# A change to a kernel

A Trainium2 kernel in raw Bass. Each change is traced through the code before it is run; then its result is given, and at the end why.

## The inputs

From the reference program:

~~~python
D_MODEL = 1024
BATCH = 1
SEQ = 512
DEPTH = 1
GRID_W = 64
D_MIX = D_MODEL
EPS = 1e-6
CONV_W = 256
CONV_K = 3
NA_HEADS = 4
NA_DH = 64
NA_W = NA_HEADS * NA_DH
NA_KH = 8
NA_KW = 16
GDN_HEADS = 4
GDN_DK = 128
GDN_DV = 128
GDN_W = GDN_HEADS * GDN_DV
GDN_CONV_K = 3
GDN_CHUNK = 64
GDN_QKV = 2 * GDN_HEADS * GDN_DK + GDN_W
IN_SPLITS = (CONV_W, CONV_W, CONV_W, NA_W, NA_W, NA_W, GDN_QKV, GDN_W, 2 * GDN_HEADS, 2 * GDN_HEADS)
D_IN = 3 * CONV_W + 3 * NA_W + GDN_QKV + GDN_W + 4 * GDN_HEADS
N_GROUPS = 4
EXPERTS_PER_GROUP = 8
N_EXPERTS = N_GROUPS * EXPERTS_PER_GROUP
TOP_K = 2
D_EXPERT = 512
MOE_BLOCK = 256
CHUNK = 64
GM_BLOCK = 128
GM_GROUP_DIM = 128
GM_WIDTH = D_MODEL
GM_GROUPS = GM_WIDTH // GM_GROUP_DIM
HG_DK = 128
HG_DV = 128
HG_HEADS = D_MODEL // 128
HG_KWIDTH = HG_HEADS * HG_DK
HG_WIDTH = HG_HEADS * HG_DV
HG_CHUNK = 16
D_FF = -((-8 * D_MODEL) // (3 * 256)) * 256
PLE_DIM = 256
ALPHA = (2.0 * DEPTH) ** 0.25
BETA = (8.0 * DEPTH) ** -0.25
def setup_inputs(seed=0):
    out = dict(first_inputs(seed))
    for name, value in second_inputs(seed + 1).items():
        if name != "x":
            out[name + "_2"] = value
    for name, value in third_inputs(seed + 2).items():
        if name != "x":
            out[name + "_3"] = value
    return out
def setup_inputs(seed=0):
    import zlib
    import numpy as np
    out = dict(_drawn_inputs(seed))
    spreads = {}
    factors = {'gdn_norm_w': 2.909,
     'router_group_b': 4.058,
     'router_expert_b': 3.47,
     'post_norm1_3': 8.0,
     'conv_b_3': 2.783,
     'conv_ln_g_3': 2.692,
     'conv_b_out_3': 2.743,
     'lambda_q1_3': 8.0,
     'lambda_k1_3': 6.316,
     'head_norm_3': 3.004,
     'pre_norm2_3': 2.756}
    for name, (base, spread) in spreads.items():
        noise = np.random.default_rng([zlib.crc32(name.encode()), seed]).standard_normal(out[name].shape)
        drawn = base * np.exp(spread * noise) if base else spread * noise
        out[name] = __import__('jax').numpy.asarray(drawn.astype(out[name].dtype))
    for name, factor in factors.items():
        out[name] = (out[name] * factor).astype(out[name].dtype)
    return out
~~~

## The kernel

This version passes the check below. Parts that the changes do not touch are left out, as marked.

~~~python
from contextlib import ExitStack
import concourse.bass as bass
from concourse import mybir
ALU = mybir.AluOpType
ACT = mybir.ActivationFunctionType
AX_X = mybir.AxisListType.X
F32 = mybir.dt.float32
R = mybir.dt.float32r
I32 = mybir.dt.int32
U32 = mybir.dt.uint32
P = 128
T = 512
TT = T // P
D = 1024
KD = D // P
# ... lines 16 to 18 left out
NA_H, NA_DH, GRID, NA_ROWS = 4, 64, 64, 8
RPB_H, RPB_W = 15, 31
GH, GD, GC = 4, 128, 64
GN = T // GC
N_EXP, D_EXP, EPG, N_GRP = 32, 512, 8, 4
CAP = 64
N_UNEVEN = 4
N_SPILL = (2 * T - N_EXP) // CAP
N_BLK = N_EXP + N_SPILL + 1
N_PAIR = N_BLK // 2
# ... lines 29 to 61 left out
CHAINS = {
# ... lines 63 to 78 left out
    "vector_a": (("small_set", 1), ("ada_summed_up", 1), ("ada_ready", 1), ("gdn_conved", 12), ("gate_t", 1), ("gate_g", 1), ("gate_done", 2), ("bias_ready", 8), ("y_conv", 2), ("na_scored", 8), ("ada_rest", 1), ("l2_done", 8),
                 ("g_diff", 8), ("scan_state", 14), ("gdn_sum", 4),
                 ("route_sub", 1), ("route_diff", 1), ("route_oh", 1), ("route_place", 1),
                 ("route_done", 1), ("x_moe", 8), ("lb_diff", 2), ("spatial", 4),
# ... lines 83 to 97 left out
def plan(w):
# ... lines 99 to 108 left out
    def cols(c0, n, step=512):
# ... lines 110 to 165 left out
    slot, places, held, loads = 0, RING, [None] * RING, [0] * RING
# ... lines 167 to 169 left out
    for i, g in enumerate(order):
# ... lines 171 to 177 left out
        loads[slot] += 1
        g.index, g.slot, g.load, g.held = i, slot, loads[slot], held[slot]
# ... lines 180 to 186 left out
RING = 4
def build(nc, w, out):
    L, order = plan(w)
    ctx = ExitStack()
    with ctx:
        sems = {}
        def sem(name):
            if name not in sems:
                sems[name] = ctx.enter_context(nc.semaphore(name))
            return sems[name]
        def signal(name):
            return sem(CHAIN_OF[name][0])
        def seen(name, value):
            chain, base = CHAIN_OF[name]
            return sem(chain), base + value
# ... lines 202 to 216 left out
        def parts(ap):
            for at, n, twin in twins[ap.tensor.name]:
                if at <= ap.offset < at + n:
                    return bass.AP(tensor=twin, offset=ap.offset - at, ap=[[n, P]] + [list(d) for d in ap.ap[1:]])
# ... lines 221 to 223 left out
        x = overlaid("x", [P, KD, T], [KD])
        h = overlaid("h", [P, KD, T], [KD])
        A = overlaid("A", [P, 48, T], [48 - PARTS_FROM], PARTS_FROM)
# ... lines 227 to 234 left out
        tok_rows = dram("tok_rows", [T, D])
# ... lines 236 to 241 left out
        def spread(ap, n, at=1):
            dims = [list(d) for d in ap.ap]
            return bass.AP(tensor=ap.tensor, offset=ap.offset, ap=dims[:at] + [[0, n]] + dims[at:])
# ... lines 245 to 255 left out
            def step(ins):
                eng.wait_ge(sem(name), then(ins, name))
            return step
        def weights_here(pe, g):
            pe.wait_ge(sem(f"ring_loaded{g.slot}"), 16 * g.load)
# ... lines 261 to 265 left out
        def project(pe, gs, rhs, first=None):
            for g in gs:
                weights_here(pe, g)
                for m in range(g.tiles):
                    tile = g.first_tile + m
                    bank_free(pe, tile)
                    for k in range(g.kt):
                        if first and g is gs[0] and m == 0:
                            first(k)
# ... lines 275 to 284 left out
        def project_deep(pe, gs, rhs):
            at, k_at = 0, 0
            for g in gs:
                last = g.tiles > 0
                weights_here(pe, g)
                first_tile = g.first_tile
                for m in range(4):
                    if k_at == 0:
                        bank_free(pe, first_tile + m)
                    for k in range(g.kt):
                        mm = pe.matmul(bank[(first_tile + m) % 4][:], ring_tile(g)[:, k, m * P:(m + 1) * P],
                                       rhs(k_at + k), start=(k_at + k == 0), stop=(last and k == g.kt - 1))
                    if last:
                        mm.then_inc(sem("tile_ready"), 1)
                if not last:
                    mm.then_inc(sem("partial_ready"), 1)
                k_at = 0 if last else k_at + g.kt
        class Slice:
            def __init__(self, g, m=None, k0=None):
                self.g, self.m, self.k0 = g, m, k0
                self.first = not m and not k0
# ... lines 306 to 337 left out
        def split_high(act, s, high, rhs=None, rhs_high=None):
            if s.before:
                act.wait_ge(sem(s.before.free[0]), s.before.free[1])
            if s.first:
                act.wait_ge(sem(f"ring_loaded{s.g.slot}"), 16 * s.g.load)
# ... lines 343 to 355 left out
        def project_begin(pe, slices, high, r_high, r_low, ready, first):
# ... lines 357 to 366 left out
            for i, s in enumerate(slices):
                tile, w_high = s.g.first_tile + s.m, s.shaped(high(s.q % 2))
                for k in range(s.g.kt):
                    if i == 0:
                        first(k)
# ... lines 372 to 374 left out
        def project_split(pe, slices, high, r_high, r_low, first=None, between=None, behind=None):
            for i, s in enumerate(slices):
# ... lines 377 to 380 left out
                for k in range(g.kt):
                    if i == 0 and first:
                        first(k)
# ... lines 384 to 390 left out
        def project_tokens_split(pe, slices, high, l_high, l_low, first):
            for i, s in enumerate(slices):
# ... lines 393 to 395 left out
                for t in range(TT):
# ... lines 397 to 399 left out
                    for k in range(2):
                        if g is slices[0].g and t == 0:
                            first(s.k0 + k)
# ... lines 403 to 409 left out
        def project_deep_split(pe, slices, high, r_high, r_low, start=True):
            for s in slices:
# ... lines 412 to 414 left out
                for m in range(4):
# ... lines 416 to 418 left out
                    for k in range(2):
                        t = slice(k * T, (k + 1) * T)
# ... lines 421 to 432 left out
        def read_tile(eng, tile, first=False):
            eng.wait_ge(sem("tile_ready"), tile + 1)
            if first and tile:
# ... lines 436 to 505 left out
        def norm_dve(dve, n, src, rstd, gain, dst, xc=None, ready=(), between=None,
                     centre=None, last=None, also=None):
# ... lines 508 to 520 left out
            if last:
                last()
# ... lines 523 to 531 left out
        W = lambda i: A[:, i, :]
# ... lines 533 to 544 left out
        def bias_loads(sp):
            for half in range(2):
                dst = bias[64 * half:64 * half + 64, :, 64 * half:64 * half + RPB_H * GRID]
                sp.dma_start(dst, w["na_bias"]).then_inc(sem("bias_in"), 16)
# ... lines 549 to 574 left out
        def ada_sum(dve, g, cond, step, ks=range(KD)):
            t = ring_tile(g)
            for k in ks:
                if k == 0:
                    dve.wait_ge(sem(f"ring_loaded{g.slot}"), 16 * g.load)
# ... lines 580 to 599 left out
        def ada_act(act, g, first=False):
            b = read_tile(act, g.first_tile, first)
# ... lines 602 to 619 left out
        late_high = lambda s: lambda slot: ring[:, 3, 2 * T * slot:2 * T * (slot + 1)]
# ... lines 621 to 698 left out
        def in_act(act):
# ... lines 700 to 707 left out
            for j, tile in enumerate(gdn_tiles):
                split(j + 4)
                if j == 9:
                    act.wait_ge(sem(f"ring_loaded{ab_in.slot}"), 16 * ab_in.load)
# ... lines 712 to 748 left out
        def conv3(dve, step, dst, src, taps):
            step(dve.tensor_scalar(dst, src, taps(1), None, ALU.mult))
            step(dve.scalar_tensor_tensor(dst[:, 1:T], src[:, 0:T - 1], taps(0), dst[:, 1:T], ALU.mult, ALU.add))
            return dve.scalar_tensor_tensor(dst[:, 0:T - 1], src[:, 1:T], taps(2), dst[:, 0:T - 1], ALU.mult, ALU.add)
# ... lines 753 to 804 left out
        probs2_t = lambda v, s: ring[:, 3, (2 * (v % 2) + s) * T:(2 * (v % 2) + s + 1) * T]
# ... lines 806 to 846 left out
        def na_dve(dve):
# ... lines 848 to 855 left out
            for v, (i, q) in enumerate(na_pairs):
# ... lines 857 to 860 left out
                for s in range(2):
                    ins = dve.scalar_tensor_tensor(na_biased(v)[:, s, :], score_bank(v, s)[:], NA_DH ** -0.5,
                                                   bias[:, 2 * i + s, at:at + T], ALU.mult, ALU.add)
# ... lines 864 to 907 left out
        def scratch(d, i):
# ... lines 909 to 912 left out
            return ring[:, 2 + d, i * T:(i + 1) * T]
# ... lines 914 to 955 left out
        def gdn_softplus_act(act):
            sp = tmp[:, 32:64]
            act.wait_ge(sem("rows_in"), 16)
            act.wait_ge(*seen("gate_t", 1))
            step = ordered(act, "gate_act")
            step(act.activation(sp, tmp[:, 0:32], ACT.Abs))
            step(act.activation(sp, sp, ACT.Exp, scale=-1.0))
            act.activation(sp, sp, ACT.Ln, bias=one).then_inc(signal("gate_softplus"), 1)
# ... lines 964 to 1267 left out
        out_high = lambda slot: ring[:, 3, (3 + 2 * slot) * T:(5 + 2 * slot) * T]
        MIXED = (0, 1, 2, 3, 12, 13, 14, 15)
        mixed_high = lambda k: ring[:, 2, (3 + k) * T:(4 + k) * T] if k < 4 else Hn(k)
# ... lines 1271 to 1305 left out
                    mixed_low(3 + j)
            mixed_low(7)
        def gdn_out_act(act):
            for j in range(GH):
                act.wait_ge(*seen("gdn_sum", j + 1))
                act.activation(W(16 + j), W(12 + j), ACT.Square).then_inc(signal("gdn_squared"), 1)
            act.preload_act_table(ACT.Ln)
            for j in range(GH):
                act.wait_ge(*seen("gdn_summed", j + 1))
                act.activation(W(20 + j), bank[4 + j][:], ACT.Ln, bias=eps, scale=1.0 / GD)\
                    .then_inc(sem("gdn_logged"), 1)
            act.wait_ge(sem("gdn_logged"), GH)
            for j in range(GH):
                act.activation(W(20 + j), W(20 + j), ACT.Exp, scale=-0.5).then_inc(signal("gdn_std"), 1)
            for j in range(GH):
                act.wait_ge(*seen("y_gdn", j + 1))
                high_of(act, mixed_high(4 + j), W(12 + j)).then_inc(sem("mixed_high"), 1)
        def gdn_out_pe(pe):
            pe.wait_ge(*seen("scan_out", 2 * GN))
            for j in range(GH):
                pe.wait_ge(*seen("gdn_squared", j + 1))
                pe.matmul(bank[4 + j][:], sq("ones"), W(16 + j), start=True, stop=True).then_inc(signal("gdn_summed"), 1)
        def out_pe(pe):
            project_split(pe, out_slices, out_high, mixed_high, lambda k: W(MIXED[k]),
                          first=lambda k: pe.wait_ge(sem("mixed_split"), k + 1),
                          behind=lambda k: norm_sum(pe, "n2", k, TMP))
            norm_sum(pe, "n2", KD - 1, TMP)
        def out_act(act):
            for j in range(KD):
                if j + 2 < len(out_slices):
                    split_high(act, out_slices[j + 2], out_high)
                act.wait_ge(sem("tile_read"), L["out"][0].first_tile + j + 1)
                norm_square(act, "n2", j, X(j), TMP)
        def add_gated(dve, gs, gate, n):
            for j, tile in enumerate(tiles_of(*gs)):
                if j + 2 < len(out_slices):
                    split_low(dve, out_slices[j + 2], out_high)
                b = read_tile(dve, tile, j == 0)
                dve.scalar_tensor_tensor(X(j), b[:], gate(j), X(j), ALU.mult, ALU.add)\
                    .then_inc(sem("tile_read"), 1)
        route_w = A[:, 32, 0:288].rearrange("p (k n) -> p k n", k=KD)
        grp8 = A[:, 33, 0:32]
        gmax8 = A[:, 33, 32:64]
        gidx8 = A[:, 33, 64:96].bitcast(U32)
        emax8 = A[:, 33, 96:128]
        eidx8 = A[:, 33, 128:160].bitcast(U32)
        gsel = A[:, 33, 160:176]
        gneg = A[:, 33, 176:192]
        gexp = A[:, 33, 192:208]
        gtop = A[:, 33, 208:212]
        gid = A[:, 33, 212:216]
        eid = A[:, 33, 216:224]
        r1 = A[:, 33, 224:228]
        r2 = A[:, 33, 228:232]
        gates = A[:, 33, 232:240]
        rank = A[:, 33, 240:248]
        over = A[:, 33, 248:256]
        slot_of = A[:, 33, 256:264]
        pos = A[:, 33, 264:272]
        up_to = A[:, 33, 272:280]
        tok_id = A[:, 33, 296:300]
        n_spill = A[:, 33, 304:336]
        spill_end = A[:, 33, 336:368]
        spill_start = A[:, 33, 368:400]
        by_rank = lambda i: A[:, 37, 32 * i:32 * i + 32]
        r_bonus, r_key, r_order, r_light, r_fold, r_extra, r_off, r_over, r_place = (by_rank(i) for i in range(9))
        of_expert = A[:, 37, 288:384]
        step64 = A[:, 37, 384:392]
        step128 = A[:, 37, 392:417]
        up128 = A[:, 38, 0:P]
        of_token = A[:, 38, P:P + 24]
        wide = A[:, 22:24, :].rearrange("p a n -> p (a n)")
        reached = A[:, 38, 160:360]
        n_pairs = A[:, 33, 400:408]
        pairs_i = A[0:1, 33, 416:417].bitcast(I32)
        logits = A[:, 34, 0:144]
        el = A[:, 34, 144:272]
        ohs = A[:, 34, 272:400]
        ohs_before = A[:, 32, 288:448]
        table_f = A[:, 34, 400:448]
        table_i = A[0:1, 34, 448:496].bitcast(I32)
        oh = A[:, 35, 0:256]
        prod = A[:, 35, 256:512]
        slot_tok = A[:, 36, 0:N_PAIR].bitcast(U32)
        slot_cur = A[:, 36, 64:66].bitcast(U32)
        slot_pairs = A[:, 36, 128:128 + 2 * N_PAIR]
        slot_now = A[:, 36, 192:194]
        on_pos = lambda i: A[:, 42 + i // 4, (i % 4) * P:(i % 4 + 1) * P]
        on_both = lambda i: A[:, 40:42, i * 32:i * 32 + N_PAIR]
        logit_rows = A[0:36, 39, :]
        def tokens_pe(pe):
            pe.wait_ge(sem("route_in"), 32)
            for k in range(KD):
                pe.wait_ge(*norm_at("n2", "out", k + 1))
                mm = pe.matmul(bank[5][0:36, :], route_w[:, k, :], Hn(k), start=(k == 0), stop=(k == KD - 1))
            mm.then_inc(sem("logit_rows"), 1)
            for i in range(2 * TT):
                if i == 1:
                    pe.wait_ge(sem("logit_rows_here"), 1)
                    for t in range(TT):
                        mm = pe.transpose(bank[4][:, 36 * t:36 * t + 36], logit_rows[:, t * P:(t + 1) * P],
                                          sq("ident")[0:36, 0:36])
                    mm.then_inc(sem("logits_here"), 1)
                if i >= 2:
                    pe.wait_ge(sem("tok_rows_ready"), i - 1)
                for k in range(4):
                    kk = 4 * (i % 2) + k
                    mm = pe.transpose(bank[6 + i % 2][:, k * P:(k + 1) * P], Hn(kk)[:, (i // 2) * P:(i // 2 + 1) * P],
                                      sq("ident"))
                mm.then_inc(signal("tok_turned"), 1)
            pe.wait_ge(*seen("route_oh", 1))
            pe.matmul(bank[4][:, 0:160], sq("ones"), ohs_before, start=True, stop=False)
            mm = pe.matmul(bank[4][:, 0:128], sq("before"), ohs, start=False, stop=True)
            mm.then_inc(signal("route_cum"), 1)
            pe.wait_ge(*seen("route_place", 1))
            for i in range(2 * TT):
                mm = pe.matmul(bank[5][:, 0:2 * N_PAIR], on_pos(i), on_both(i), start=(i == 0), stop=(i == 2 * TT - 1))
            mm.then_inc(signal("slot_tokens"), 1)
        def tokens_act(act):
            act.wait_ge(*seen("y_gdn", GH))
            rw = A[:, 32, 0:288].rearrange("p (k n) -> p k n", k=KD)
            act.dma_start(rw[:, :, 0:4], w["router_group_w"].rearrange("(k p) n -> p k n", p=P))\
                .then_inc(sem("route_in"), 16)
            act.dma_start(rw[:, :, 4:36], w["router_expert_w"].rearrange("(k p) n -> p k n", p=P))\
                .then_inc(sem("route_in"), 16)
        def tokens_act2(act):
            act.wait_ge(sem("logit_rows"), 1)
            act.activation(logit_rows, bank[5][0:36, :], ACT.Copy).then_inc(sem("logit_rows_here"), 1)
            for i in range(2 * TT):
                if i == 5:
                    act.wait_ge(*seen("route_sub", 1))
                    act.activation(gexp, gexp, ACT.Exp).then_inc(signal("route_exp"), 1)
                act.wait_ge(*seen("tok_turned", i + 1))
                act.activation(W(i), bank[6 + i % 2][:], ACT.Copy).then_inc(sem("tok_rows_ready"), 1)
            act.wait_ge(sem("tok_rows_ready"), 2 * TT)
            act.dma_start(tok_rows.rearrange("(t p) n -> p t n", p=P),
                          A[:, 0:8, :].rearrange("p (t a) n -> p t (a n)", t=TT)).then_inc(sem("tok_out"), 16)
            act.wait_ge(*seen("route_diff", 1))
            act.activation(r1, r1, ACT.Exp).then_inc(signal("route_exp"), 1)
        def route_dve(dve):
            step = ordered(dve, "route_dve")
            iota = square_iota
            dve.tensor_scalar(step64, iota[:, 0:8], float(CAP), None, ALU.mult)
            dve.tensor_scalar(step128, iota[:, 0:N_PAIR + 1], float(P), None, ALU.mult)
            dve.tensor_scalar(up128, iota, float(P), None, ALU.subtract)
            step(dve.tensor_scalar(r_bonus, iota[:, 0:32], -1.0, None, ALU.mult))
            for i, far in enumerate((1.0, -1.0)):
                dve.memset(r_bonus[:, i:i + 1], far * 2.0 ** 20)
            for t in range(TT):
                step(dve.tensor_scalar(tok_id[:, t:t + 1], part_id[:, 0:1], float(P * t), None, ALU.add))
# ... lines 1456 to 1481 left out
                step(dve.max_index(eidx8[:, s8], emax8[:, s8], el[:, 32 * t:32 * t + 32]))
            step(dve.tensor_copy(eid.rearrange("p (t n) -> p t n", t=TT), t4(eidx8)[:, :, 0:2]))
            dve.tensor_tensor(r1, t4(emax8)[:, :, 1], t4(emax8)[:, :, 0], ALU.subtract).then_inc(signal("route_diff"), 1)
            e32 = lambda ap: ap.rearrange("p (s n) -> p s n", n=32)
            step(dve.tensor_tensor(e32(oh), spread(iota[:, 0:32], 8), spread(eid, 32, at=2), ALU.is_equal))
            ohk = oh.rearrange("p (t k n) -> p t k n", t=TT, k=2)
            step(dve.tensor_tensor(t4(ohs), ohk[:, :, 0, :], ohk[:, :, 1, :], ALU.add))
            ob = lambda t: ohs_before[:, 32 * t:32 * t + 32]
            oc = lambda t: ohs[:, 32 * t:32 * t + 32]
            dve.memset(ob(0), 0.0)
            step(dve.tensor_copy(ob(1), oc(0)))
            for t in range(2, TT):
                step(dve.tensor_tensor(ob(t), ob(t - 1), oc(t - 1), ALU.add))
            dve.tensor_tensor(ob(TT), ob(TT - 1), oc(TT - 1), ALU.add).then_inc(signal("route_oh"), 1)
            dve.wait_ge(*seen("route_exp", 2))
            step(dve.tensor_scalar(r2, r1, 1.0, None, ALU.add))
            step(dve.reciprocal(r2, r2))
            step(dve.tensor_tensor(gates[:, 0:4], r2, gtop, ALU.mult))
            step(dve.tensor_tensor(gates[:, 4:8], gates[:, 0:4], r1, ALU.mult))
            dve.wait_ge(*seen("route_cum", 1))
            pk = prod.rearrange("p (t k n) -> p t k n", t=TT, k=2)
            for k in range(2):
                step(dve.tensor_tensor(pk[:, :, k, :], ohk[:, :, k, :], t4(bank[4][:, 0:128]), ALU.mult))
            step(dve.tensor_reduce(rank, e32(prod), AX_X, ALU.add))
            cnt = bank[4][:, 128:160]
            step(dve.scalar_tensor_tensor(r_key, cnt, 32.0, r_bonus, ALU.mult, ALU.add))
            step(dve.tensor_tensor(e32(wide), spread(r_key, 32), spread(r_key, 32, at=2), ALU.is_gt))
            step(dve.tensor_reduce(r_order, e32(wide), AX_X, ALU.add))
            step(dve.tensor_scalar(r_light, r_order, 15.5, None, ALU.is_gt))
            step(dve.tensor_scalar(r_fold, r_order, -1.0, 15.5, ALU.mult, ALU.add))
            step(dve.scalar_tensor_tensor(r_fold, r_order, 15.5, r_fold, ALU.subtract, ALU.max))
            step(dve.tensor_scalar(r_extra, r_fold, 15.0 - N_UNEVEN, CAP / 2.0, ALU.is_gt, ALU.mult))
            step(dve.scalar_tensor_tensor(r_extra, r_fold, 15.0, r_extra, ALU.is_lt, ALU.mult))
            step(dve.scalar_tensor_tensor(r_off, r_extra, float(CAP), r_light, ALU.add, ALU.mult))
            step(dve.scalar_tensor_tensor(r_over, r_light, 2.0 * CAP, r_extra, ALU.mult, ALU.add))
            base, away, above = (of_expert[:, 32 * i:32 * i + 32] for i in range(3))
            step(dve.scalar_tensor_tensor(above, r_off, -2.0, r_over, ALU.mult, ALU.add))
            step(dve.scalar_tensor_tensor(base, r_fold, -float(P), r_off, ALU.mult, ALU.add))
            step(dve.scalar_tensor_tensor(r_over, cnt, float(CAP), above, ALU.subtract, ALU.subtract))
            step(dve.tensor_tensor(prod.rearrange("p (e n) -> p e n", n=8), spread(r_over, 8, at=2), spread(step64, 32),
                                   ALU.is_gt))
            step(dve.tensor_reduce(n_spill, prod.rearrange("p (e n) -> p e n", n=8), AX_X, ALU.add))
            step(dve.tensor_tensor_scan(spill_end, sq("ones")[:, 0:32], n_spill, 0.0, ALU.mult, ALU.add))
            step(dve.tensor_tensor(spill_start, spill_end, n_spill, ALU.subtract))
            step(dve.scalar_tensor_tensor(away, spill_start, float(CAP), above, ALU.mult, ALU.subtract))
            step(dve.tensor_tensor(away, away, base, ALU.subtract))
            each = wide[:, 0:768].rearrange("p (s a n) -> p s a n", s=8, a=3)
            step(dve.tensor_tensor(each, spread(e32(oh), 3, at=2),
                                   spread(of_expert.rearrange("p (a n) -> p a n", a=3), 8), ALU.mult))
            got = of_token.rearrange("p (s a) -> p s a", s=8)
            step(dve.tensor_reduce(got, each, AX_X, ALU.add))
            step(dve.scalar_tensor_tensor(over, rank, float(CAP), got[:, :, 2], ALU.subtract, ALU.is_ge))
            step(dve.tensor_tensor(over, over, got[:, :, 1], ALU.mult))
            step(dve.scalar_tensor_tensor(slot_of, rank, 15.5 * P, got[:, :, 0], ALU.add, ALU.add))
            step(dve.tensor_tensor(slot_of, slot_of, over, ALU.add))
            reach = reached.rearrange("p (s n) -> p s n", s=8)
            step(dve.tensor_tensor(reach, spread(slot_of, N_PAIR + 1, at=2), spread(step128, 8), ALU.is_ge))
            step(dve.tensor_reduce(up_to, reach, AX_X, ALU.add))
            step(dve.scalar_tensor_tensor(pos, up_to, -float(P), slot_of, ALU.mult, ALU.add))
            pair_all = A[:, 40, 0:256].rearrange("p (i n) -> p i n", i=2 * TT)[:, :, 0:N_PAIR]
            gate_all = A[:, 41, 0:256].rearrange("p (i n) -> p i n", i=2 * TT)[:, :, 0:N_PAIR]
            by_kind = lambda ap: ap.rearrange("p (t k) n -> p t k n", k=2)
            dve.tensor_tensor(A[:, 42:44, :].rearrange("p a n -> p (a n)").rearrange("p (i n) -> p i n", n=P),
                              spread(up128, 2 * TT), spread(pos, P, at=2), ALU.is_equal)
            step(dve.tensor_tensor(pair_all, reach[:, :, 0:N_PAIR], reach[:, :, 1:N_PAIR + 1], ALU.subtract))
            for k in range(2):
                step(dve.tensor_tensor(by_kind(gate_all)[:, :, k, :], by_kind(pair_all)[:, :, k, :],
                                       spread(gates[:, 4 * k:4 * k + 4], N_PAIR, at=2), ALU.mult))
            tok2 = spread(spread(tok_id, 2, at=2), N_PAIR, at=3)
            dve.tensor_tensor(by_kind(pair_all), by_kind(pair_all), tok2, ALU.mult).then_inc(signal("route_place"), 1)
            step(dve.scalar_tensor_tensor(r_place, r_fold, -2.0, r_light, ALU.mult, ALU.add))
            step(dve.tensor_scalar(r_place, r_place, float(N_EXP - 1), None, ALU.add))
            step(dve.tensor_scalar(n_pairs, iota[:, 0:8], 2.0, None, ALU.mult))
            step(dve.tensor_scalar(n_pairs, n_pairs, spill_end[:, 31:32], None, ALU.is_lt))
            step(dve.tensor_reduce(rank[:, 0:1], n_pairs, AX_X, ALU.add))
            step(dve.tensor_scalar(pairs_i, rank[0:1, 0:1], float(N_EXP // 2), None, ALU.add))
            dve.wait_ge(*seen("slot_tokens", 1))
            step(dve.tensor_copy(slot_pairs.rearrange("p (i c) -> p c i", c=2),
                                 bank[5][:, 0:2 * N_PAIR].rearrange("p (c i) -> p c i", c=2)))
            dve.tensor_copy(slot_tok, bank[5][:, 0:N_PAIR]).then_inc(signal("route_done"), 1)
            dve.wait_ge(*seen("route_done", 1))
            row0 = lambda ap: ap[0:1]
            e32w = row0(wide).rearrange("p (s n) -> p s n", n=32)
            step(dve.tensor_tensor(e32w, spread(row0(iota)[:, 0:32], 32, at=2), spread(row0(r_place), 32), ALU.is_equal))
            step(dve.tensor_tensor(e32w, e32w, spread(row0(iota)[:, 0:32], 32), ALU.mult))
            step(dve.tensor_reduce(row0(table_f)[:, 0:32], e32w, AX_X, ALU.add))
            e32s = row0(wide)[:, 0:512].rearrange("p (s n) -> p s n", n=32)
            step(dve.tensor_tensor(e32s, spread(row0(iota)[:, 0:16], 32, at=2), spread(row0(spill_end), 16), ALU.is_ge))
            step(dve.tensor_reduce(row0(table_f)[:, 32:48], e32s, AX_X, ALU.add))
            step(dve.tensor_scalar(row0(table_f), row0(table_f), float(N_EXP - 1), None, ALU.min))
            dve.tensor_copy(table_i, row0(table_f)).then_inc(sem("route_table"), 1)
        moe_w = lambda s, i: (ring[:, i, :] if s == 0 and i < 3 else
                              ring[:, 3, :] if i == 0 else
                              A[:, 8 * (i - 1):8 * i, :].rearrange("p a n -> p (a n)"))
        rows_in = A[:, 16:18, :].rearrange("p a n -> p (a n)")
        rows_t = A[:, 20:22, :].rearrange("p a n -> p (a n)")
        moe_y_hi = A[:, 28:30, :].rearrange("p a n -> p (a n)")
# ... lines 1579 to 1584 stand in the diff
        def pairs(eng):
            eng.wait_ge(*seen("route_done", 1))
            return eng.value_load(pairs_i, min_val=N_EXP // 2, max_val=N_PAIR)
        def moe_sync(sp):
            mats = [w[f"expert_w{i}"].rearrange(f"e (p k) n -> e p (k n)", p=P) for i in (1, 3, 2)]
            def load(j, s, e):
                sp.dma_start(moe_w(s, j), e).then_inc(sem(f"moe_w{j}{s}"), 16)
            sp.wait_ge(sem("tile_ready"), L["out"][-1].first_tile + 4)
            for s, j in ((0, 0), (1, 0), (0, 1), (0, 2), (1, 2)):
                load(j, s, mats[j][s])
            sp.wait_ge(sem("tok_out"), 16)
# ... lines 1596 to 1608 stand in the diff
            pool.sem_inc(sem("moe_rows_turned"), 1)
            with pool.Fori(0, n) as i:
                pool.wait_ge(sem("moe_rows_turned"), i + 1)
                pool.tensor_copy(slot_cur[:, 0:1], slot_tok[:, bass.ds(i, 1)]).then_inc(sem("moe_idx"), 1)
                pool.wait_ge(sem("moe_idx"), i + 1)
                pool.sem_inc(sem("moe_gathers"), 1)
                pool.indirect_dma_start(rows_in, None, tok_rows, bass.IndirectOffsetOnAxis(ap=slot_cur[:, 0:1], axis=0))\
                    .then_inc(sem("moe_rows"), 16)
        def moe_pe(pe):
            n = pairs(pe)
            pe.wait_ge(*seen("slot_tokens", 1))
            pe.sem_inc(sem("moe_comb"), 8)
            def comb(i, outs):
                if outs[0] == 0:
                    pe.wait_ge(sem("moe_y_lo"), i)
                for o in outs:
                    pe.wait_ge(sem("moe_added"), 8 * i + o)
                    c, out = slice(o * P, (o + 1) * P), bank[COMB_BANK[o % 4]][:]
                    pe.matmul(out, parts(moe_y_hi[:, c]), parts(slot_hot), start=True, stop=False)
                    pe.matmul(out, parts(moe_y_lo[:, c]), parts(slot_hot), start=False, stop=True)\
                        .then_inc(sem("moe_comb"), 1)
            def rows_turn(i):
                pe.wait_ge(sem("moe_rows"), 16 * i + 16)
                pe.wait_ge(sem("moe_rows_t"), i + 1)
# ... lines 1633 to 1648 stand in the diff
                pe.wait_ge(sem("moe_added"), 8 * i)
                for f in range(4):
                    mm = pe.transpose(head(bank[6][:], f), hid[:, f:D_EXP:4], sq("ident"))
                mm.then_inc(sem("moe_hid_turned"), 1)
                pe.wait_ge(sem("moe_hid_t"), i)
                pe.wait_ge(sem("moe_added"), 8 * i + 2)
                for s in range(2):
                    pe.wait_ge(sem(f"moe_w2{s}"), 16 * i)
                wt = [moe_w(s, 2).rearrange("p (f n) -> p f n", f=4) for s in range(2)]
                for h_ in range(2):
                    for f in range(4):
                        for s, own_ in shares:
                            mm = pe.matmul(bank[h_][own_, :], hid_t[:, f * P + own_.start:f * P + own_.stop],
# ... lines 1662 to 1677 stand in the diff
            with pe.Fori(N_UNEVEN + 2, n) as i:
                pair(i, EVEN, EVEN)
            down(n, EVEN)
            comb(n, range(KD))
        gain_mean = lambda k: A[:, 18 + k // 4, (k % 4) * P:(k % 4 + 1) * P]
        rstd3, square3 = W(42), W(43)
        def moe_dve(dve):
            n = pairs(dve)
            dve.sem_inc(sem("moe_hid"), 1)
            dve.sem_inc(sem("moe_added"), 11)
            for k in range(KD):
                dve.tensor_scalar(gain_mean(k), sq("mean"), col("final_norm_w", k), None, ALU.mult)
            for c in range(TT):
                ins = dve.tensor_scalar(head(token_row, c), sq("iota"), float(P * c), None, ALU.add)
            ins.then_inc(sem("moe_token"), 1)
            dve.wait_ge(sem("moe_token"), 1)
            def gate(i):
                dve.wait_ge(sem("moe_silu"), i + 1)
                dve.wait_ge(sem("moe_upped"), i + 1)
                dve.tensor_tensor(hid, gate_act, bank[5][:], ALU.mult).then_inc(sem("moe_hid"), 1)
            def hid_copy(i):
                dve.wait_ge(sem("moe_hid_turned"), i)
                dve.tensor_copy(hid_t, bank[6][:]).then_inc(sem("moe_hid_t"), 1)
            def outward(i):
                hid_copy(i)
                dve.wait_ge(sem("moe_comb"), 8 * i)
                dve.tensor_copy(slot_now, slot_pairs[:, bass.ds(2 * i - 2, 2)]).then_inc(sem("moe_now"), 1)
                dve.wait_ge(sem("moe_now"), i)
                dve.tensor_scalar(parts(slot_hot), token_row, slot_now[:, 0:1], None, ALU.is_equal)
                dve.wait_ge(sem("moe_y_hi"), i)
                for c in range(2):
                    s = slice(c * T, (c + 1) * T)
                    ins = dve.scalar_tensor_tensor(parts(moe_y_lo[:, s]), bank[c][:], slot_now[:, 1:2],
                                                   parts(moe_y_hi[:, s]), ALU.mult, ALU.subtract)
                ins.then_inc(sem("moe_y_lo"), 1)
            def add(i, outs, last=False):
                for o in outs:
                    dve.wait_ge(sem("moe_comb"), 8 * i + (o + 1))
                    dve.scalar_tensor_tensor(X(o), bank[COMB_BANK[o % 4]][:], mod[:, 40 + o:41 + o], X(o),
                                             ALU.mult, ALU.add).then_inc(sem("moe_added"), 1)
                    if last:
                        dve.wait_ge(sem("moe_added"), 8 * i + (o + 4))
                        dve.sem_inc(signal("x_moe"), 1)
            gate(0)
            with dve.Fori(1, n) as i:
                outward(i)
                add(i, range(4))
                gate(i)
                add(i, range(4, KD))
            outward(n)
            add(n, range(KD), last=True)
        def moe_act(act):
            n = pairs(act)
            act.sem_inc(sem("moe_rows_t"), 1)
            def rows_copy(i):
                act.wait_ge(sem("moe_rows_turned"), i + 2)
                for c in range(2):
                    ins = act.activation(rows_t[:, c * T:(c + 1) * T], bank[2 + c][:], ACT.Copy)
                ins.then_inc(sem("moe_rows_t"), 1)
            def silu(i):
                act.wait_ge(sem("moe_gated"), i + 1)
                act.wait_ge(sem("moe_hid"), i + 1)
                act.activation(gate_act, bank[4][:], ACT.Silu).then_inc(sem("moe_silu"), 1)
            def out(i):
                act.wait_ge(sem("moe_downed"), i)
                act.wait_ge(sem("moe_now"), i)
                for c in range(2):
                    ins = act.activation(parts(moe_y_hi[:, c * T:(c + 1) * T]), bank[c][:], ACT.Copy, scale=slot_now[:, 1:2])
                ins.then_inc(sem("moe_y_hi"), 1)
            rows_copy(0)
            silu(0)
            with act.Fori(1, n) as i:
# ... lines 1750 to 1765 left out
        def block1_sync(sp):
            sp.dma_start(vecs[:, 0:N_COLS], w["vectors"]).then_inc(sem("vectors_in"), 16)
            load_weights(sp, order[:1])
            sp.dma_start(x[:, :, :], w["x"]).then_inc(sem("x_in"), 16)
            load_weights(sp, order[1:8])
            bias_loads(sp)
            load_weights(sp, order[8:L["out"][-1].index + 1])
            moe_sync(sp)
        def load_weights(sp, gs):
            for g in gs:
                if g.held:
                    name, v = g.held.release
                    sp.wait_ge(sem(name), v)
                if g.also:
                    name, v = g.also
                    sp.wait_ge(sem(name) if isinstance(name, str) else name, v)
                sp.dma_start(ring_tile(g), g.src).then_inc(sem(f"ring_loaded{g.slot}"), 16)
# ... lines 1783 to 1898 left out
        def row_of(name, n, at=0):
            src = w["rows2"]
            return bass.AP(tensor=src.tensor, offset=src.offset + ROW2[name] + at, ap=[[0, P], [1, n]])
# ... lines 1902 to 1938 left out
        def gmlp_pe(pe):
# ... lines 1940 to 1954 left out
            project_split(pe, wa_slices, gm_high, y_high, lambda k: W(8 + k),
                          first=lambda k: pe.wait_ge(sem("y_a_split"), k + 1))
# ... lines 1957 to 2053 left out
        def hg_own(j, i):
            return ring[:, L["i2"][j % 2].slot, i * T:(i + 1) * T]
# ... lines 2056 to 2058 left out
        hg_levels = lambda j: ring[:, L["i2"][j % 2].slot, 2 * T:5 * T]
# ... lines 2060 to 2134 left out
        def hg_pe(pe):
            project_split(pe, fq_slices, fqi_high, X, Hn, first=lambda k: pe.wait_ge(*seen("x0_moved", k + 1)))
            project_tokens_split(pe, i_slices, fqi_high, X, Hn, lambda k: None)
            pe.wait_ge(*seen("x0_whole", KD))
            def scores(j):
# ... lines 2140 to 2143 left out
                for i, span in enumerate(SPANS):
                    for at in range(0, T, span):
# ... lines 2146 to 2191 left out
            project_split(pe, wb_slices, wbo_high, lambda k: W(8 + k), lambda k: W(24 + k),
                          first=lambda k: pe.wait_ge(sem("y_b_split"), k + 1))
            project_split(pe, wo_slices, wbo_high, lambda k: W(16 + k), W,
                          first=lambda k: pe.wait_ge(sem("merged_split"), k + 1), behind=lambda k: wo_mean(pe, k))
# ... lines 2196 to 2397 left out
        def ffn2_act(act):
# ... lines 2399 to 2407 left out
            for n, i in enumerate(FFN):
# ... lines 2409 to 2419 left out
                ada_act(act, L[f"ada3{2 * n + 1}"][0], first=True)
# ... lines 2421 to 2496 left out
        def block2_dve(dve):
# ... lines 2498 to 2513 left out
            norm_dve(dve, "ln0", X, W(46), lambda k: col("ln0_g_2", k), X, xc=X,
                     ready=(norm_at("n3", "squared", KD),), centre=centre, between=variance,
                     last=lambda: step(dve.tensor_tensor(W(46), W(46), rstd3, ALU.mult)), also=x0_split)
# ... lines 2517 to 2528 left out
        def block2_sync(sp):
            sp.wait_ge(sem("moe_written"), 1)
            load_weights(sp, order[L["v2"][0].index:])
# ... lines 2532 to 2542 left out
        att_rows = lambda q: ring[:, 2, 4 * T:6 * T] if q % 2 else h[:, 6:8, :].rearrange("p a n -> p (a n)")
# ... lines 2544 to 2568 left out
        in3_high = lambda slot: ring[:, 2, 2 * T * slot:2 * T * (slot + 1)]
        in3_x_high = lambda k: ring[:, 3, k * T:(k + 1) * T]
        conv_sq, conv_r = (lambda i: ring[:, 2, (4 + i) * T:(5 + i) * T]), ring[:, 2, 6 * T:7 * T]
# ... lines 2572 to 2575 left out
        coo_high = lambda slot: ring[:, 2, 2 * T * slot:2 * T * (slot + 1)]
        conv_high = lambda k: ring[:, 3, k * T:(k + 1) * T]
# ... lines 2578 to 2645 left out
        def in3_dve(dve):
# ... lines 2647 to 2649 left out
            def conv(n):
                for at in range(done[0], min(done[0] + n, TAPS)):
# ... lines 2652 to 2657 left out
                    else:
                        ins = dve.scalar_tensor_tensor(y[:, i:T], u[:, 0:T - i], tap, y[:, i:T], ALU.mult, ALU.add)
# ... lines 2660 to 2699 left out
        EARLY, LATE = slice(0, (TT - 1) * P), slice((TT - 1) * P, T)
# ... lines 2701 to 2918 left out
        def out3_pe(pe):
            project_split(pe, wo3_slices, coo_high, lambda k: W(8 + k), W,
                          first=lambda k: pe.wait_ge(sem("merged3_split"), 5 + k // 4),
# ... lines 2922 to 3040 left out
        def final_sync(sp):
            for i in range(2 * TT):
                sp.wait_ge(sem("final_copied"), i + 1)
                sp.dma_start(out.rearrange("b (t p) (c n) -> t p c (b n)", p=P, c=2)[i % TT][:, i // TT, :], W(i))\
                    .then_inc(sem("stored"), 16)
            sp.wait_ge(sem("stored"), 16 * 2 * TT)
# ... lines 3047 to 3053 left out
        def _(sp):
            for f in sync_program:
                f(sp)
# ... lines 3057 to 3072 left out
def squares():
# ... lines 3074 to 3078 left out
    pair = lambda a, b: np.concatenate([a, b], axis=1)
# ... lines 3080 to 3084 left out
    m = {
        "ident": s == c, "ones": s >= 0 * c, "mean": (s >= 0 * c) / D,
        "inc_f": chunk & (c >= s), "inc_b": chunk & (c <= s), "str_f": chunk & (c > s), "str_b": chunk & (c < s),
        "gdn_f": pair(c64 >= s64, near64 & (c64 > s64)), "gdn_b": pair(c64 <= s64, near64 & (c64 < s64)),
        "gdn_far": pair(~near64 & (c64 > s64), ~near64 & (c64 < s64)), "gdn_id": pair(c64 == s64, c64 < 0 * s64),
# ... lines 3090 to 3094 left out
def window_mask():
    import numpy as np
    c, k = np.arange(GRID)[:, None], np.arange(GRID)[None, :]
    first = np.clip(c - 8, 0, GRID - 16)
    return np.tile(np.where((k >= first) & (k < first + 16), 0.0, -BIG).astype(np.float32), (2, 1))
# ... lines 3100 to 3105 left out
def rope_tables():
# ... lines 3107 to 3109 left out
    ang = (np.arange(T, dtype=np.float32)[None, :] * np.tile(inv, 4)[:, None]).astype(np.float32)
    keep = np.broadcast_to((np.arange(T) % HC != 0).astype(np.float32), (P, T))
# ... lines 3112 to 3116 left out
def swapped_heads(w3):
    import numpy as np
    cols = np.arange(w3.shape[1])
    for first in (2048 + 512, 3072 + 512):
        cols[first:first + 512] = cols[first:first + 512].reshape(4, 2, 64)[:, ::-1].reshape(-1)
    return np.ascontiguousarray(w3[:, cols])
def lay_out(inputs):
# ... lines 3124 to 3128 left out
    arrays["x"] = np.ascontiguousarray(np.asarray(inputs["x"])[0].T.reshape(KD, P, T).transpose(1, 0, 2))
    arrays["na_bias"] = na_bias(np.asarray(inputs["na_rpb"])[0])
    arrays["vectors"] = np.ascontiguousarray(
        np.concatenate([np.asarray(inputs[n]).reshape(-1, P) for n, _ in VECTORS]).T)
# ... lines 3133 to 3139 left out
def kernel(**inputs):
# ... lines 3141 to 3146 left out
    out = nc.dram_tensor("out_x", (1, T, D), F32, kind="ExternalOutput").ap()
# ... lines 3148 to 3150 left out
~~~

## The check

Each version is built for the chip and then run in the instruction-level simulator with its race detector on. The run must end, and the outputs must be finite and agree with the reference within bounds. A version can fail by a data race, a semaphore race, a deadlock, NaN or inf, wrong values, a read of memory that it has not written, or a refusal by the build. The simulator fills memory that was never written with NaN and refuses most reads of bytes that still belong to an earlier tile.

## Change 1, to the kernel above

~~~diff
--- before.py
+++ after.py
@@ -1579,6 +1579,7 @@
         moe_y_lo = A[:, 30:32, :].rearrange("p a n -> p (a n)")
         slot_hot, token_row = W(25), W(27)
         COMB_BANK = (6, 0, 1, 7)
+        moe_first = lambda s: (h[:, :, :] if s == 0 else A[:, 38:46, :]).rearrange("p a n -> p (a n)")
         EVEN = ((0, slice(0, CAP)), (1, slice(CAP, P)))
         UNEVEN = tuple((i // 3, slice(32 * i, 32 * i + 32)) for i in range(4))
         hid, gate_act, hid_t = W(24), W(26), W(41)
@@ -1596,13 +1597,29 @@
             load(1, 1, mats[1][1])
             n = pairs(sp)
             sp.wait_ge(sem("route_table"), 1)
-            with sp.Fori(1, n) as i:
-                es = [sp.value_load(table_i[:, bass.ds(2 * i + s, 1)], min_val=0, max_val=N_EXP - 1)
-                      for s in range(2)]
-                for j in range(3):
-                    sp.wait_ge(sem(f"moe_{('gated', 'upped', 'downed')[j]}"), i)
-                    for s in range(2):
-                        load(j, s, mats[j][bass.ds(es[s], 1), :, :].rearrange("e p n -> (e p) n"))
+            def experts(i):
+                return [sp.value_load(table_i[:, bass.ds(2 * i + s, 1)], min_val=0, max_val=N_EXP - 1)
+                        for s in range(2)]
+            def matrix(j, e):
+                return mats[j][bass.ds(e, 1), :, :].rearrange("e p n -> (e p) n")
+            def loads(j, es, after):
+                sp.wait_ge(sem(f"moe_{('gated', 'upped', 'downed')[j]}"), after)
+                for s in range(2):
+                    load(j, s, matrix(j, es[s]))
+            es = experts(1)
+            for s in range(2):
+                sp.dma_start(moe_first(s), matrix(0, es[s])).then_inc(sem(f"moe_first{s}"), 16)
+            loads(0, experts(2), 1)
+            loads(1, es, 1)
+            loads(2, es, 1)
+            with sp.Fori(2, n - 1) as i:
+                es = experts(i)
+                loads(1, es, i)
+                loads(2, es, i)
+                loads(0, experts(i + 1), i + 1)
+            es = experts(n - 1)
+            loads(1, es, n - 1)
+            loads(2, es, n - 1)
         def moe_pool(pool):
             n = pairs(pool)
             pool.wait_ge(sem("tok_out"), 16)
@@ -1633,16 +1650,16 @@
                 for k in range(KD):
                     mm = pe.transpose(bank[2 + k // 4][:, (k % 4) * P:(k % 4 + 1) * P], rows_in[:, k:D:KD], sq("ident"))
                 mm.then_inc(sem("moe_rows_turned"), 1)
-            def into(i, j, shares):
+            def into(i, j, shares, weights=moe_w, loaded=None):
                 if j == 0:
                     pe.wait_ge(sem("moe_rows_t"), i + 2)
                     pe.wait_ge(sem("moe_hid"), i + 1)
                 for s in range(2):
-                    pe.wait_ge(sem(f"moe_w{j}{s}"), 16 * i + 16)
+                    pe.wait_ge(*(loaded(s) if loaded else (sem(f"moe_w{j}{s}"), 16 * i + 16 * j)))
                 for k in range(KD):
                     for s, own_ in shares:
                         mm = pe.matmul(bank[4 + j][own_, :], rows_t[:, k * P + own_.start:k * P + own_.stop],
-                                       moe_w(s, j)[:, k * T:(k + 1) * T], start=(k == 0), stop=(k == KD - 1))
+                                       weights(s, j)[:, k * T:(k + 1) * T], start=(k == 0), stop=(k == KD - 1))
                 mm.then_inc(sem(("moe_gated", "moe_upped")[j]), 1)
             def down(i, shares):
                 pe.wait_ge(sem("moe_hid"), i + 1)
@@ -1662,16 +1679,16 @@
                                            wt[s][:, f, h_ * T:(h_ + 1) * T], start=(f == 0), stop=(f == 3))
                 mm.then_inc(sem("moe_downed"), 1)
             rows_turn(0)
-            into(0, 0, EVEN)
+            into(0, 0, EVEN, loaded=lambda s: (sem(f"moe_w0{s}"), 16))
             into(0, 1, EVEN)
-            def pair(i, last, this):
+            def pair(i, last, this, **first):
                 rows_turn(i)
                 down(i, last)
-                into(i, 0, this)
+                into(i, 0, this, **first)
                 comb(i, range(4))
                 into(i, 1, this)
                 comb(i, range(4, KD))
-            pair(1, EVEN, UNEVEN)
+            pair(1, EVEN, UNEVEN, weights=lambda s, j: moe_first(s), loaded=lambda s: (sem(f"moe_first{s}"), 16))
             with pe.Fori(2, N_UNEVEN + 1) as i:
                 pair(i, UNEVEN, UNEVEN)
             pair(N_UNEVEN + 1, UNEVEN, EVEN)
~~~

### Trace

1. The diff by hunk.
- Hunk 1 adds `moe_first(s)`: for s=0 all of `h` (8 x 512 columns), for s=1 `A[:, 38:46, :]`, flattened to 4096 columns.
- Hunk 2 (SP) rewrites the expert loads. Pair 1's first matrix goes to `moe_first`, counted on `moe_first0/1`. Pair 2's first matrix goes to `moe_w(s, 0)` after `moe_gated` 1. A loop over 2..n-2 follows, then a tail for pair n-1.
- Hunk 3 (PE `into`) takes `weights` and `loaded`. The default wait becomes `16 * i + 16 * j`.
- Hunk 4 (PE) gives pair 0 the wait `moe_w0{s}` >= 16, and pair 1 the `moe_first` weights and semaphores.

2. Semaphore counts for j=0. The preamble `load(0, s, ...)` raises `moe_w0s` to 16 for pair 0. `loads(0, experts(2), 1)` raises it to 32 for pair 2. The loop at i=2 loads pair 3 and gives 48; the last trip, i=n-2, loads pair n-1 and gives 16(n-1). PE asks 16 for pair 0 through `loaded`, `moe_first{s}` >= 16 for pair 1, and 16*i for i>=2: 32, 48, ..., 16(n-1). They agree. For j=1 the default is 16i+16, as before, and `moe_w1s` goes 16 (pair 0), 32 (pair 1), up to 16n. `down(i)` still asks `moe_w2s` >= 16*i, and SP supplies 16 for pair 0, then 16 for each of pairs 1..n-1. The counts close.

3. Overwrite guards on `moe_w`. Does pair 2's early load overwrite pair 0's matrix too soon? It waits `moe_gated` >= 1, the increment on the last matmul of pair 0's gate; pair 1 no longer reads `moe_w(s, 0)`. In the loop, `loads(0, experts(i + 1), i + 1)` waits `moe_gated` >= i+1, so pair i has finished. `upped` >= i and `downed` >= i release pair i-1's matrices for pair i. No two DMAs on one `moe_w` semaphore are in flight together, because each such wait implies that PE already saw the preceding count.

4. Does the SP order deadlock? For i=2, SP waits `upped` >= 2 (pair 1's up), `downed` >= 2 (`down(2)` in pair 2), then `gated` >= 3 (pair 2's gate). PE in pair 2 runs `down(2)` with `moe_w2s` >= 32 (loaded before the loop), then `into(2, 0)` with `moe_w0s` >= 32 (loaded before the loop), then `into(2, 1)` with 48, loaded at the head of that trip. In the tail, pair n-1 needs `moe_w0` loaded at i=n-2 and `moe_w1`, `moe_w2` from the tail. No cycle appears.

5. Table indices. N_SPILL is (1024-32)//64 = 15, N_BLK is 48, N_PAIR is 24. The largest index is 2*(n-1)+1 = 47 for n=24, within the 48 entries of `table_i`. In the loop, i+1 is at most n-1, the same bound. `n` is at least 16, so the loop has trips. Expressions on `n` such as `2 * i - 2` with i=n already stand in `outward(n)`. How many registers SP may hold is not printed; two loads before, four inside and two after is a modest number.

6. `moe_first(0)` = `h`. The question is whether anyone still reads `h` when SP issues the DMA. SP has waited `route_table`, which DVE increments after `seen("slot_tokens", 1)`. PE raises `slot_tokens` after the logit matmuls and all `Hn(kk)` transposes; the Trainium skill's tensor engine page has matmuls completing in program order. So the PE reads of `Hn` are finished. The printed MoE functions name no `h`, and the readers of it in block 2 come after `moe_written`. This half closes on the `route_table` wait.

7. `moe_first(1)` = `A[:, 38:46]`, who used it before? 38 holds `up128`, `of_token`, `reached`; 39 `logit_rows`; 40-41 `pair_all`, `gate_all`; 42-45 `on_pos`. The last readers are the PE matmuls on `on_pos(i), on_both(i)`, finished with `slot_tokens`, and the `route_dve` operations on 38, which precede `route_table` on DVE. `logit_rows` is read by PE before that too. Earlier occupants are therefore released.

8. Who uses 38..45 during the MoE? The context line directly under hunk 1 says `hid, gate_act, hid_t = W(24), W(26), W(41)`. `W = lambda i: A[:, i, :]`, so `hid_t` is `A[:, 41, :]`, row 3 of the eight in `moe_first(1)`, columns 1536 to 2047 of its 4096. The matmul for k=3, s=1 in `into(1, 0)` reads exactly `[k * T:(k + 1) * T]` = 1536:2048.
 `rstd3, square3 = W(42), W(43)` also lie there; their uses are not in the printed MoE loop.

9. Is `hid_t` touched while `moe_first(1)` is in use? PE in `pair(1)` runs `rows_turn(1)`, `down(1)`, then `into(1, 0)`. In `down(1)` PE transposes `hid` to bank 6, increments `moe_hid_turned`, and waits `moe_hid_t` >= 1. DVE in `outward(1)` runs `hid_copy(1)`: `dve.wait_ge(sem("moe_hid_turned"), 1)`, then `dve.tensor_copy(hid_t, bank[6][:])`. PE then reads `hid_t[:, f * P + ...]` as stationary operand, increments `moe_downed`, and only afterwards, in `into(1, 0)`, waits `moe_first1` >= 16.

10. Is anything ordering the DMA into `A[:, 41]` against that copy? The DMA is issued by SP after `route_table`, with no wait on `moe_hid_t` or `moe_downed`. Its completion reaches only `moe_first1`, whose sole printed waiter is PE in `into(1, 0)`, after DVE's write has been required by `moe_hid_t`. DVE's path to the copy is `gate(0)` (`moe_silu`, `moe_upped`) and `moe_hid_turned`; none of these implies `moe_first1`. `loads(0, experts(2), 1)` waits on PE, not on the DMA. So the DMA write and the DVE write of the same bytes are unordered, and the DMA write and PE's `hid_t` reads in `down(1)` are unordered as well. The Trainium skill's DMA page leaves only the completion semaphore as ordering.

11. What the values would be. If the DMA lands before `hid_copy(1)`, the usual timing, the copy replaces columns 1536:2048 of the second share's gate weights with transposed hidden values, and pair 1 multiplies by them. If it lands later, `hid_t` itself may be spoilt. When it lands early, rows served by share s=1 of pair 1, an expert's tokens, come out wrong. The values are finite; the overlap is also independent of the routing, since pair 1 always runs.

12. Weighing. Counts, guards, SP order, table bounds and `h` close. The one fault is `moe_first(1)` covering `hid_t`. No semaphore connects the DMA with DVE's write on any schedule, so the race detector should be met at pair 1, before the outputs can be compared. Wrong values are the second consequence. The forecast is a data race on `A[:, 41, :]`.

Verdict before the run: it fails with a data race (chance of passing: 3 in 100).

### Result

The version failed with a data race.

~~~text
RaceCondition: Single-core race (core 0)
WRITE(A) without proper synchronization with prior op WRITE(A) that updates moe_first1 to 16, but this WRITE only waited on moe_first1 >= 0. The prior op is SDMA packets on HWDGE queue of SP (qSPDynamicHW) engines 0,1,2,3,4,5,6,7,8,9,10,11,12,13,14,15 (#33 on engine 0).
Prior Instruction I-142 :  SP DMACopy out=[dt.float32@A_set+19456:[[24576, 128], [1, 4096]], R64[SP_bcreg0_lo:SP_bcreg0_hi]] in=[dt.float32@in_expert_w1_set:R[SP_tmp_140][[4096, 128], [1, 4096]], R64[SP_bcreg0_lo:SP_bcreg0_hi]] queue=qSPDynamicHW mode=Copy oob_is_err=True cce_op=AluOpType.bypass single_packet=False ant_dge_precooked=True  update:S[moe_first1]+=16
Current Instruction I-17436 : DVE TensorCopy wait:S[moe_hid_turned]>=R[DVE_DVE_moe_dve_fori_17430_i_snap_17433] out=[dt.float32@A_set+20992:[[24576, 128], [1, 512]]] in=[dt.float32@bank6_set:[[512, 128], [1, 512]]]  update:S[moe_hid_t]++1
~~~

## Why change 1 failed

Another version passed the same check. Against the failing version:

~~~diff
--- before.py
+++ after.py
@@ -1378,6 +1378,7 @@
         reached = A[:, 38, 160:360]
         n_pairs = A[:, 33, 400:408]
         pairs_i = A[0:1, 33, 416:417].bitcast(I32)
+        last_pair_i = A[0:1, 33, 417:418].bitcast(I32)
         logits = A[:, 34, 0:144]
         el = A[:, 34, 144:272]
         ohs = A[:, 34, 272:400]
@@ -1555,6 +1556,7 @@
             step(dve.tensor_scalar(n_pairs, n_pairs, spill_end[:, 31:32], None, ALU.is_lt))
             step(dve.tensor_reduce(rank[:, 0:1], n_pairs, AX_X, ALU.add))
             step(dve.tensor_scalar(pairs_i, rank[0:1, 0:1], float(N_EXP // 2), None, ALU.add))
+            step(dve.tensor_scalar(last_pair_i, rank[0:1, 0:1], float(N_EXP // 2 - 1), None, ALU.add))
             dve.wait_ge(*seen("slot_tokens", 1))
             step(dve.tensor_copy(slot_pairs.rearrange("p (i c) -> p c i", c=2),
                                  bank[5][:, 0:2 * N_PAIR].rearrange("p (c i) -> p c i", c=2)))
@@ -1582,7 +1584,7 @@
         moe_first = lambda s: (h[:, :, :] if s == 0 else A[:, 38:46, :]).rearrange("p a n -> p (a n)")
         EVEN = ((0, slice(0, CAP)), (1, slice(CAP, P)))
         UNEVEN = tuple((i // 3, slice(32 * i, 32 * i + 32)) for i in range(4))
-        hid, gate_act, hid_t = W(24), W(26), W(41)
+        hid, gate_act, hid_t = W(24), W(26), W(23)
         def pairs(eng):
             eng.wait_ge(*seen("route_done", 1))
             return eng.value_load(pairs_i, min_val=N_EXP // 2, max_val=N_PAIR)
@@ -1595,7 +1597,8 @@
                 load(j, s, mats[j][s])
             sp.wait_ge(sem("tok_out"), 16)
             load(1, 1, mats[1][1])
-            n = pairs(sp)
+            sp.wait_ge(*seen("route_done", 1))
+            last = sp.value_load(last_pair_i, min_val=N_EXP // 2 - 1, max_val=N_PAIR - 1)
             sp.wait_ge(sem("route_table"), 1)
             def experts(i):
                 return [sp.value_load(table_i[:, bass.ds(2 * i + s, 1)], min_val=0, max_val=N_EXP - 1)
@@ -1612,14 +1615,14 @@
             loads(0, experts(2), 1)
             loads(1, es, 1)
             loads(2, es, 1)
-            with sp.Fori(2, n - 1) as i:
+            with sp.Fori(2, last) as i:
                 es = experts(i)
                 loads(1, es, i)
                 loads(2, es, i)
                 loads(0, experts(i + 1), i + 1)
-            es = experts(n - 1)
-            loads(1, es, n - 1)
-            loads(2, es, n - 1)
+            es = experts(last)
+            loads(1, es, last)
+            loads(2, es, last)
         def moe_pool(pool):
             n = pairs(pool)
             pool.wait_ge(sem("tok_out"), 16)
~~~

`moe_first(1)` is `A[:, 38:46, :]`, while `hid, gate_act, hid_t = W(24), W(26), W(41)` leaves `hid_t` in row 41, inside it. The message gives the same arithmetic: the DMA I-142 starts at 19456 = 38 × 512 and runs 4096 columns, and the DVE copy I-17436 starts at 20992 = 41 × 512, so it overwrites columns 1536 to 2047 of the matrix.

SP issues I-142 after `route_table` and counts it only on `moe_first1`. DVE reaches `dve.tensor_copy(hid_t, bank[6][:])` through `moe_silu`, `moe_upped` and `moe_hid_turned`. PE waits for `moe_first1` only in `into(1, 0)`, after `down(1)` has already required that copy. Hence "only waited on moe_first1 >= 0".

In the starting kernel no expert load went to rows 38 to 45, so row 41 was free for `hid_t`.

The repair's `W(23)` takes `hid_t` out of the DMA's range. That is a cure: the overlap is gone. The repair also reads the loop bound from `last_pair_i` in place of `n - 1`; the message does not concern those lines. Row 23 belonged to `wide`, which DVE last uses before `route_table`.

A chip could be harmed. The Trainium skill's DMA page makes the full completion count the sign that data has landed. A DMA landing before the copy loses a slice of the expert's gate weights; one landing between the copy and `down(1)`'s reads spoils `hid_t`. The resulting values were not run.

The trace in hindsight. The forecast was right, and by the real cause. Steps 8 to 10 decided it: the overlap at row 41, PE's late wait, and no path from `moe_first1` to the DVE copy.

Two steps are false. Step 7 puts `on_pos` in rows 42 to 45; `42 + i // 4` with i up to 7 gives rows 42 and 43 only, and the printed routing code names no holder of rows 44 and 45. Step 5 says "two loads before"; `experts(1)` and `experts(2)` make four table loads before the loop, besides the one for `n`. The other counts recompute: 16, 32 up to 16(n-1) on `moe_w0s`, 16n on `moe_w1s`, index 47 for n = 24.

Step 5's remark on registers and step 6's on block 2 readers of `h` rested on lines not printed. Step 11's "usual timing" is a guess. The result settles the unordered write pair and that the build accepted the program; wrong values were not run.

To carry over. When a change prefetches data into rows taken as free, check every alias of those rows, here `W(i)` against `A[:, a:b, :]`, for a writer that runs before the first wait on the prefetch's own semaphore.
